# A change to a kernel

A Trainium2 kernel in Tile for eight cores. Each change is traced through the code before it is run; then its result is given, and at the end why.

## The inputs

From the reference program:

~~~python
D_MODEL = 1024
BATCH = 1
SEQ = 1024
DEPTH = 1
N_Q_HEADS = 16
N_KV_HEADS = 4
HEAD_DIM = 64
ROT_DIM = HEAD_DIM // 4
ROPE_THETA = 500000.0
WINDOW = 128
BLOCK = 128
CONV_DIM = D_MODEL
CONV_WIDTH = 31
D_FF = 4 * D_MODEL
N_BRANCH = 2
EPS = 1e-6
Q_W = N_Q_HEADS * HEAD_DIM
KV_W = N_KV_HEADS * HEAD_DIM
GATE_W = N_BRANCH * D_MODEL
IN_W = Q_W + 2 * KV_W + 2 * CONV_DIM + GATE_W
kernel_name = "hybrid_swa_sink_conformer_conv_gated_block"
_drawn_inputs = setup_float32
def setup_float32(seed: int = 0) -> dict:
    key = jax.random.key(0)
    ks = jax.random.split(key, 20)
    f32 = jnp.float32
    n = lambda k, shape, scale: jax.random.normal(k, shape, f32) * scale
    L = DEPTH
    return {
        "x": n(ks[0], (BATCH, SEQ, D_MODEL), 1.0),
        "norm1_g": 1.0 + n(ks[1], (L, D_MODEL), 0.02),
        "w_in": n(ks[2], (L, D_MODEL, IN_W), D_MODEL ** -0.5),
        "gate_b": n(ks[3], (L, GATE_W), 0.02),
        "q_norm_g": 1.0 + n(ks[4], (L, HEAD_DIM), 0.02),
        "k_norm_g": 1.0 + n(ks[5], (L, HEAD_DIM), 0.02),
        "sinks": n(ks[6], (L, N_Q_HEADS), 0.5),
        "w_attn_out": n(ks[7], (L, Q_W, D_MODEL), Q_W ** -0.5),
        "conv_w": n(ks[8], (L, CONV_WIDTH, CONV_DIM), CONV_WIDTH ** -0.5),
        "conv_b": n(ks[9], (L, CONV_DIM), 0.02),
        "conv_norm_g": 1.0 + n(ks[10], (L, CONV_DIM), 0.02),
        "conv_norm_b": n(ks[11], (L, CONV_DIM), 0.02),
        "w_conv_out": n(ks[12], (L, CONV_DIM, D_MODEL), CONV_DIM ** -0.5),
        "w_out": n(ks[13], (L, D_MODEL, D_MODEL), D_MODEL ** -0.5),
        "norm2_g": 1.0 + n(ks[14], (L, D_MODEL), 0.02),
        "w_up": n(ks[15], (L, D_MODEL, D_FF), D_MODEL ** -0.5),
        "w_down": n(ks[16], (L, D_FF, D_MODEL), D_FF ** -0.5),
    }
def setup_float32(seed=0):
    import zlib
    import numpy as np
    out = dict(_drawn_inputs(seed))
    spreads = {}
    factors = {'norm1_g': 6.23,
     'gate_b': 8.0,
     'q_norm_g': 8.0,
     'k_norm_g': 8.0,
     'sinks': 200.0,
     'conv_b': 15.528,
     'conv_norm_g': 79.833,
     'conv_norm_b': 76.433,
     'norm2_g': 8.784}
    for name, (base, spread) in spreads.items():
        noise = np.random.default_rng([zlib.crc32(name.encode()), seed]).standard_normal(out[name].shape)
        drawn = base * np.exp(spread * noise) if base else spread * noise
        out[name] = __import__('jax').numpy.asarray(drawn.astype(out[name].dtype))
    for name, factor in factors.items():
        out[name] = (out[name] * factor).astype(out[name].dtype)
    return out
def setup_inputs():
    return {k: jnp.asarray(v).astype(jnp.bfloat16) for k, v in setup_float32(0).items()}
~~~

## The kernel

This version passes the check below. Parts that the changes do not touch are left out, as marked.

~~~python
import functools
import numpy as np
import concourse.bass as bass
from concourse import mybir
from concourse.libnrt import (
    TRN2_NUM_CORES_PER_NODE,
    PhysicalAddress,
    get_dma_mask_from_physical,
    logical_to_physical_core_id,
)
from concourse.kernels.custom_comms.operand import DstId, remote_transfer
NODE = TRN2_NUM_CORES_PER_NODE
ALU = mybir.AluOpType
ACTF = mybir.ActivationFunctionType
BF = mybir.dt.bfloat16
F32 = mybir.dt.float32
I32 = mybir.dt.int32
EPS = 1e-6
SYNC = mybir.DependencyInfo(mybir.DependencyClass.Sync, mybir.DependencyReason.DATA)
NEG = -1.0e30
RING = 9
NARROW = (12, 13, 14, 15)
CHUNKS = (256, 256, 256, 256)
ALL8 = ("core_a", "core_b", "hbm")
def input_shard_spec():
    return {
        "x": (None, ALL8, None),
        "w_up": (None, None, "hbm"),
        "w_down": (None, "hbm", None),
    }
@functools.cache
def phys_map(par):
    return {
        logical_to_physical_core_id(lg, par, trn_type="TRN2"): lg for lg in range(NODE)
    }
@functools.cache
def inv_map(par):
    return {v: k for k, v in phys_map(par).items()}
def low_engines(mask, n):
    got = [e for e in range(16) if mask >> e & 1][:n]
    assert len(got) == n
    return sum(1 << e for e in got)
@functools.cache
def route(par, phys, r, n):
    lg = phys_map(par)[phys]
    pd = inv_map(par)[lg - lg % 8 + r]
    return pd, low_engines(get_dma_mask_from_physical(phys, pd), n)
@functools.cache
def n_arms():
    same = all(
        phys_map(0)[p] == phys_map(1)[p]
        and all(route(0, p, r, 8) == route(1, p, r, 8) for r in range(8))
        for p in range(NODE)
    )
    return NODE if same else 4 * NODE
def send(tc, cc, sem, src, dst_of, rank_of, n, arrivals=None):
    for arm in tc.SwitchCoreId([mybir.EngineType.Pool], n=n_arms()):
        rank = arm.logical % 8
        pd, mask = route(arm.node_id_4 & 1, arm.pa.phys, rank_of(rank), n)
        pa = PhysicalAddress.from_phys(pd)
        cc.remote_dma_fused(
            [
                remote_transfer(
                    dst_ids=[DstId(rid=pa.rid, pnc=pa.pnc)],
                    dma_engine_mask=mask,
                    remote_sem=sem.sem,
                    src=src,
                    dst=dst_of(rank),
                )
            ]
        )
        if arrivals is not None and rank == 0:
            cc.wait_inc(sem, arrivals[0], acquire=arrivals[1])
def rope_table():
    inv = 1.0 / (np.float32(500000.0) ** (np.arange(0, 16, 2, dtype=np.float32) / 16))
    pos = np.arange(1024, dtype=np.float32)
    ang = (pos[:, None] * inv[None, :].astype(np.float32)).astype(np.float32)
    c, s = np.cos(ang), np.sin(ang)
    t = np.zeros((8, 128, 34), np.float32)
    t[:, :, 0:16] = np.concatenate([c, c], 1).reshape(8, 128, 16)
    t[:, :, 16:32] = np.concatenate([-s, s], 1).reshape(8, 128, 16)
    t[1:, :, 32] = 1.0
    t[0, :, 33] = NEG
    return t
def bc(ap, shape):
    return ap.to_broadcast(shape)
def kernel(tc, ins, outs):
    nc = tc.nc
    ET = mybir.EngineType
    with (
        tc.sbuf_pool(name="cst", bufs=1) as cst,
        tc.sbuf_pool(name="wts", bufs=1) as wts,
        tc.sbuf_pool(name="act", bufs=1) as act,
        tc.psum_pool(name="psp", bufs=1) as psp,
        tc.manual_schedule(engines={ET.PE, ET.Activation, ET.DVE, ET.Pool}),
    ):
        emit(tc, nc, ins, outs[0][0], cst, wts, act, psp)
def emit(tc, nc, ins, out, cst, wts, act, psp):
    V, S, G, T = nc.vector, nc.scalar, nc.gpsimd, nc.tensor
    w_in = ins["w_in"][0].rearrange("(k p) f -> p k f", p=128)
    LNEXP, EXPTANH = "natural_log_exp_and_others", "exp_and_others"
    S.preload_act_table_set(LNEXP)
    def ps_f32(name):
        return psp.tile([128, 512], F32, name=name, tag="b", bufs=6)
    def ps_tr(name):
        return psp.tile([128, 8, 128], BF, name=name, tag="t", bufs=2)
    def flat(ap):
        return ap.rearrange("p i n -> p (i n)")
    x_sb = act.tile([128, 1024], BF, name="x_sb", tag="xs")
    nc.sync.dma_start(out=x_sb[:], in_=ins["x"][0])
    cvec = cst.tile([8, 5, 128], BF, name="cvec")
    def vec(i, nm, eng=G):
        eng.dma_start(
            out=cvec[:, i, :], in_=ins[nm][0].rearrange("(t p) -> t p", p=128)
        )
    vec(0, "norm1_g", nc.scalar)
    cw = cst.tile([32, 1024], BF, name="cw")
    V.memset(cw[:], 0.0)
    gqs = cst.tile([128, 64], BF, name="gqs")
    gks = cst.tile([128, 64], BF, name="gks")
    snk_b = cst.tile([128, 16], BF, name="snk_b")
    nc.scalar.dma_start(out=gks[:], in_=ins["k_norm_g"][0].partition_broadcast(128))
    ident = cst.tile([128, 128], BF, name="ident")
    warm = cst.tile([128, 128], BF, name="warm")
    V.memset(warm[:], 0.0)
    G.memset(ident[:], 1.0)
    G.affine_select(
        out=ident[:],
        in_=ident[:],
        compare_op=ALU.is_equal,
        fill=0.0,
# ... lines 132 to 135 left out
    hrecv = act.tile([128, 8, 32], BF, name="hrecv")
    kvr = act.tile([128, 772], BF, name="kvr")
    hTp = act.tile([128, 8, 128], BF, name="hTp")
    tgR = act.tile([128, 2, 4, 128], BF, name="tgR")
    hpart = act.tile([128, 8, 128], BF, name="hpart")
    prec = [act.tile([128, 512], BF, name=f"prec{c}") for c in range(2)]
    allo = [act.tile([128, 8, n], BF, name=f"allo{c}") for c, n in enumerate(CHUNKS)]
    glu = act.tile([128, 8, 164], BF, name="glu")
    with tc.collective(
        replica_groups=[list(range(8))],
        shared_outs=[hrecv[:], glu[:, 4:8, :], kvr[:], hpart[:], hTp[:], tgR[:]]
        + [p[:] for p in prec]
        + [a[:] for a in allo],
        sems=8 + len(CHUNKS),
    ) as cc:
        tab_d = nc.inline_tensor(rope_table(), name="rope_tab")
        tab = cst.tile([128, 34], F32, name="tab")
        pid = nc.gpsimd.partition_id()
        G.dma_start(
            out=tab[:],
            in_=tab_d[bass.ds(pid, 1), :, :].rearrange("a p f -> p (a f)"),
        )
        gbv = cst.tile([8, 128], BF, name="gbv")
        for b in range(2):
            G.dma_start(
                out=gbv[4 * b : 4 * b + 4, :],
                in_=ins["gate_b"][0, bass.ds(pid % 2 * 512 + b * 1024, 512)].rearrange(
                    "(t p) -> t p", p=128
                ),
            )
        sp_id = nc.sync.partition_id()
        sp_half = sp_id % 2 * 512
        in_flight = []
        def later(out, in_):
            return lambda: nc.sync.dma_start(out=out, in_=in_)
        small = [later(gqs[:], ins["q_norm_g"][0].partition_broadcast(128))]
        small.append(later(snk_b[:], ins["sinks"][0].partition_broadcast(128)))
        for i, nm in enumerate(("conv_b", "conv_norm_g", "conv_norm_b")):
            for a, o in enumerate((sp_half, 512 - sp_half)):
                src = ins[nm][0, bass.ds(o, 512)].rearrange("(t p) -> t p", p=128)
                small.append(later(cvec[4 * a : 4 * a + 4, 2 + i, :], src))
        src = ins["norm2_g"][0].rearrange("(t p) -> t p", p=128)
        small.append(later(cvec[:, 1, :], src))
        def queue(out, in_):
            d = nc.sync.dma_start(out=out, in_=in_)
            depth = 2 if len(in_flight) in NARROW else 3
            if len(in_flight) >= depth:
                tc.add_manual_dep(d.ins, in_flight[-depth].ins.name, SYNC)
            in_flight.append(d)
            if len(in_flight) > 2:
                for put in small[:2]:
                    put()
                del small[:2]
        def load(shape, name, src):
            w = wts.tile(shape, BF, name=name, tag="wa", bufs=RING)
            n = shape[1] // 2
            for a in range(2):
                queue(w[:, a * n : a * n + n, :], src[:, a * n : a * n + n, :])
            return w
        wg = []
        def load_gate(b, half):
            if not half:
                wg.append(
                    wts.tile([128, 8, 512], BF, name=f"wg{b}", tag="wa", bufs=RING)
                )
            c0 = 3584 + b * 1024 + half * 256
            queue(
                wg[b][:, :, half * 256 : half * 256 + 256],
                w_in[:, :, bass.ds(sp_half + c0, 256)],
            )
        wkv = load([128, 8, 512], "wkv", w_in[:, :, 1024:1536])
        for a, o in enumerate((sp_half, 512 - sp_half)):
            nc.sync.dma_start(
                out=cw[0:31, a * 512 : a * 512 + 512],
                in_=ins["conv_w"][0][:, bass.ds(o, 512)],
            )
        wq, wc = [], []
        for j in range(2):
            cs = slice(j * 512, (j + 1) * 512)
            wq.append(load([128, 8, 512], f"wq{j}", w_in[:, :, cs]))
            w = wts.tile([128, 8, 2, 256], BF, name=f"wc{j}", tag="wa", bufs=RING)
            for h in (1, 0):
                c0 = 1536 + h * 1024 + j * 256
                queue(w[:, :, h, :], w_in[:, :, bass.ds(sp_half + c0, 256)])
            wc.append(w)
        for b in range(2):
            for half in range(2):
                load_gate(b, half)
        mask = cst.tile([128, 256], F32, name="mask")
        G.memset(mask[:], 0.0)
        G.affine_select(
            out=mask[:, 0:128],
            in_=mask[:, 0:128],
            compare_op=ALU.is_ge,
# ... lines 230 to 234 left out
        G.affine_select(
            out=mask[:, 128:256],
            in_=mask[:, 128:256],
            compare_op=ALU.is_ge,
            fill=NEG,
            base=0,
            pattern=[[-1, 128]],
            channel_multiplier=1,
        )
        ones_d = cst.tile([128, 128], BF, name="ones_d")
        G.memset(ones_d[:], 1.0 / 1024)
        epst = cst.tile([128, 1], F32, name="epst")
        V.memset(epst[:], EPS)
        def rsqrt(o, i):
            S.activation(o, i, ACTF.Ln, bias=epst[:])
            S.activation(o, o, ACTF.Exp, scale=-0.5)
        kvo = act.tile([128, 772], BF, name="kvo")
        vo = kvo[:, 512:772].rearrange("p (h d) -> p h d", h=4)
        vr = kvr[:, 512:772].rearrange("p (h d) -> p h d", h=4)
        G.memset(vo[:, :, 64:65], 1.0)
        G.memset(glu[:, 0:4, 160:164], 0.0)
        gluP = act.tile([128, 4, 164], BF, name="gluP", tag="c3")
        G.memset(gluP[:, :, 0:32], 0.0)
        G.memset(gluP[:, :, 160:164], 0.0)
        def pair(r):
            return r ^ 1
        def after(r):
            return (r + 1) % 8
        def even(r):
            return r if r % 2 else (r + 2) % 8
        junk = act.tile([128, 1024], BF, name="n1_sq", tag="b2", bufs=3)
        ss1 = act.tile([128, 1], F32, name="ss1")
        rs1 = act.tile([128, 1], F32, name="rs1")
        S.activation(junk[:], x_sb[:], ACTF.Square, scale=1.0 / 32, accum_out=ss1[:])
        rsqrt(rs1[:], ss1[:])
        pw = psp.tile([128, 128], F32, name="pw", tag="t", bufs=2)
        def keep_warm(n):
            for _ in range(n):
                T.matmul(pw[:], lhsT=warm[:], rhs=warm[:], start=True, stop=True)
        keep_warm(24)
        ptx = psp.tile([128, 8, 128], BF, name="ptx", tag="b", bufs=6)
        for k in range(8):
            T.transpose(ptx[:, k, :], x_sb[:, k * 128 : (k + 1) * 128], ident[:])
        xT = act.tile([128, 8, 128], BF, name="xT")
        ptc = psp.tile([128, 8, 128], BF, name="ptc", tag="b", bufs=6)
        T.transpose(ptc[:, 0, 0:8], cvec[:, 0, :], ident[0:8, 0:8])
        cv = cst.tile([128, 6, 8], F32, name="cv")
        h_bf = act.tile([128, 1024], BF, name="h_bf", tag="b2", bufs=3)
        V.tensor_scalar(h_bf[:], x_sb[:], rs1[:], None, op0=ALU.mult)
        V.tensor_copy(cv[:, 0, :], ptc[:, 0, 0:8])
        hT = act.tile([128, 8, 128], BF, name="hT")
        pts = [ps_tr("pt_h0"), ps_tr("pt_h1")]
        for k in (0, 1, 2, 5, 6, 7, 3, 4):
            T.transpose(
                pts[k // 5][:, k, :], h_bf[:, k * 128 : (k + 1) * 128], ident[:]
            )
        V.tensor_tensor(
            hT[:, 0:5], pts[0][:, 0:5], bc(cv[:, 0, 0:5].unsqueeze(2), [128, 5, 128]),
            op=ALU.mult,
        )
        for k in range(5, 8):
            S.mul(hT[:, k, :], pts[1][:, k, :], cv[:, 0, k : k + 1])
        send(tc, cc, cc.sems[0], hT[:], lambda r: hTp[:], pair, 16)
        ptw = ps_tr("ptw")
        for i in range(8):
            T.transpose(
                ptw[:, i, 0:32], cw[:, i * 128 : (i + 1) * 128], ident[0:32, 0:32]
            )
        wT = cst.tile([128, 8, 32], F32, name="wT")
        S.mul(wT[:], ptw[:, :, 0:32], 0.5)
        i4 = cst.tile([128, 32], BF, name="i4")
        with nc.allow_low_precision("0/1 sum"):
            V.tensor_reduce(
                out=i4[:],
                in_=ident[:].rearrange("p (t c) -> p c t", t=4),
                axis=mybir.AxisListType.X,
                op=ALU.add,
            )
        w4 = cst.tile([128, 8, 4, 8], F32, name="w4")
        for t in range(4):
# ... lines 315 to 318 left out
                )
        d4 = wts.tile([128, 8, 32, 32], BF, name="d4", tag="d4")
        def taps(i, eng):
            eng.tensor_tensor(
                d4[:, i],
                bc(w4[:, i].rearrange("p q g -> p (q g)").unsqueeze(2), [128, 32, 32]),
                bc(i4[:].unsqueeze(1), [128, 32, 32]),
                op=ALU.mult,
            )
        for i in range(2, 4):
            taps(i, G)
        def proj(name, w):
            p = ps_f32(name)
            for k in range(8):
                T.matmul(
                    p[:],
                    lhsT=hT[:, k, :],
                    rhs=w[:, k, :],
                    start=(k == 0),
                    stop=(k == 7),
                )
            return p
        gqk = cst.tile([128, 20, 64], F32, name="gqk")
        V.tensor_copy(gqk[:, 16:20, :], bc(gks[:].unsqueeze(1), [128, 4, 64]))
        pkv = proj("pkv", wkv)
        T.transpose(ptc[:, 5, 0:8], gbv[:], ident[0:8, 0:8])
        qkf = act.tile([128, 20, 64], F32, name="qkf", tag="w5", bufs=2)
        qks = act.tile([128, 20, 64], F32, name="qks", tag="w5", bufs=2)
        qkb = act.tile([128, 20, 64], BF, name="qkb", tag="c1")
        ssq = act.tile([128, 20], F32, name="ssq")
        rsq = act.tile([128, 20], F32, name="rsq")
        ra = act.tile([128, 20, 16], F32, name="ra")
        rb = act.tile([128, 20, 16], F32, name="rb")
        kd = act.tile([128, 4, 2, 64], BF, name="kd")
        qT = act.tile([128, 8, 128], BF, name="qT")
        def qk_sq(p, h0, n):
            hs = slice(h0, h0 + n)
            pv = p[:, 0 : n * 64].rearrange("p (h d) -> p h d", d=64)
            S.activation(qks[:, hs, :], pv, ACTF.Square, scale=0.125)
        def qk_rms(p, h0, n):
            hs = slice(h0, h0 + n)
            V.reduce_sum(out=ssq[:, hs], in_=qks[:, hs, :], axis=mybir.AxisListType.X)
            rsqrt(rsq[:, hs], ssq[:, hs])
        def qk_scale(p, h0, n):
            hs = slice(h0, h0 + n)
            pv = p[:, 0 : n * 64].rearrange("p (h d) -> p h d", d=64)
            V.tensor_tensor(
                qkf[:, hs, :], pv, bc(rsq[:, hs].unsqueeze(2), [128, n, 64]), op=ALU.mult
            )
        def qk_rope(h0, n, E, parts=(0, 1)):
            for part in parts:
                (rope_a, rope_b)[part](slice(h0, h0 + n), n, E)
        def rope_a(hs, n, E):
            E.tensor_tensor(
                ra[:, hs, :], qkf[:, hs, 0:16], gqk[:, hs, 0:16], op=ALU.mult
            )
            E.tensor_tensor(qkb[:, hs, :], qkf[:, hs, :], gqk[:, hs, :], op=ALU.mult)
        def rope_b(hs, n, E):
            for a in range(2):
                E.tensor_tensor(
                    rb[:, hs, a * 8 : a * 8 + 8],
                    ra[:, hs, 8 - a * 8 : 16 - a * 8],
                    bc(tab[:, 16 + a * 8 : 24 + a * 8].unsqueeze(1), [128, n, 8]),
                    op=ALU.mult,
                )
            E.tensor_tensor(
                ra[:, hs, :],
                ra[:, hs, :],
                bc(tab[:, 0:16].unsqueeze(1), [128, n, 16]),
                op=ALU.mult,
            )
            E.tensor_tensor(qkb[:, hs, 0:16], ra[:, hs, :], rb[:, hs, :], op=ALU.add)
        snk = cst.tile([128, 16], F32, name="snk")
        tgO = act.tile([128, 2, 4, 128], BF, name="tgO")
        tgP = act.tile([128, 2, 4, 128], BF, name="tgP", tag="c2")
        def gates_mm(b, src, name, p=None, tiles=range(4)):
            p = p or ps_f32(f"pgt{name}{b}")
            for i in tiles:
                for k in range(8):
                    T.matmul(
                        p[:, i * 128 : (i + 1) * 128],
                        lhsT=wg[b][:, k, i * 128 : (i + 1) * 128],
                        rhs=src[:, k, :],
                        start=(k == 0),
                        stop=(k == 7),
                    )
            return p
        def gates_act(b, p, dst, tiles=range(4)):
            for i in tiles:
                S.activation(
                    dst[:, b, i, :],
                    p[:, i * 128 : (i + 1) * 128],
                    ACTF.Tanh,
                    bias=cv[:, 5, 4 * b + i : 4 * b + i + 1],
                    scale=0.5,
                )
        hsend = act.tile([128, 8, 32], BF, name="hsend")
        x4 = act.tile([128, 8, 4, 160], BF, name="x4", tag="x4")
        def conv_mm(c, src, name, p=None, hs=(1, 0)):
            p = p or ps_f32(f"pc{name}{c}")
            for h in hs:
                for i in range(2):
                    for k in range(8):
                        T.matmul(
                            p[:, h * 256 + i * 128 : h * 256 + (i + 1) * 128],
                            lhsT=wc[c][:, k, h, i * 128 : (i + 1) * 128],
                            rhs=src[:, k, :],
                            start=(k == 0),
                            stop=(k == 7),
                        )
            return p
        def conv_sig(name, p):
            sg = act.tile([128, 256], F32, name=f"sg{name}", tag="f2", bufs=4)
            S.activation(sg[:], p[:, 256:512], ACTF.Tanh, scale=0.5)
            return sg
        def conv_glu(dst, c, p, sg):
            V.scalar_tensor_tensor(
                dst[:, 2 * c : 2 * c + 2, 32:160],
                sg[:].rearrange("p (i n) -> p i n", i=2),
                1.0,
                p[:, 0:256].rearrange("p (i n) -> p i n", i=2),
                op0=ALU.add,
                op1=ALU.mult,
            )
        def spread(ts, lo, hi):
            v, s, g = V.tensor_copy, S.copy, G.tensor_copy
            on = ((v, v, v, v), (v, v, v, v), (s, s, s, g), (v, v, g, g))
            for t in range(4):
                for q in range(4):
                    a, b = max(lo - t, 0), min(hi - t, 160)
                    on[t][q](
                        x4[32 * t : 32 * t + 32, ts, q, a:b],
                        glu[32 * q : 32 * q + 32, ts, a + t : b + t],
                    )
        mx = act.tile([128, 16], F32, name="mx")
        ngm = act.tile([128, 16], F32, name="ngm")
        esk = act.tile([128, 16], F32, name="esk")
        den = act.tile([128, 16], F32, name="den")
        at = act.tile([128, 1024], BF, name="at", tag="b2", bufs=3)
        def scores_mm(g):
            pe, po = ps_f32(f"pse{g}"), ps_f32(f"pso{g}")
            for part, kk in ((1, kvo), (0, kvr)):
                for j in range(4):
                    h = 4 * g + j
                    rows = slice(64 * (j % 2), 64 * (j % 2) + 64)
                    p = po if j % 2 else pe
                    o = (j // 2) * 256 + part * 128
                    T.matmul(
                        p[:, o : o + 128],
                        lhsT=qT[rows, h // 2, :],
                        rhs=kk[rows, g * 128 : g * 128 + 128],
                        start=True,
                        stop=True,
                    )
            return pe, po
        def softmax(g, pe, po):
            sm, pb = softmax_v(g, pe, po)
            softmax_s(g, sm, pb)
            return pb
        def softmax_v(g, pe, po, mid=None):
            gs = slice(4 * g, 4 * g + 4)
            sm = act.tile([128, 4, 256], F32, name=f"sm{g}", tag="sm", bufs=2)
            pb = act.tile([128, 4, 256], BF, name=f"pb{g}", tag="pb", bufs=2)
            for j in range(4):
                if mid and j == 2:
                    mid()
                h = 4 * g + j
                p = po if j % 2 else pe
                o = (j // 2) * 256
                V.tensor_tensor_reduce(
                    sm[:, j, :],
                    p[:, o : o + 256],
                    mask[:],
                    1.0,
                    -3.0e38,
                    op0=ALU.add,
                    op1=ALU.max,
                    accum_out=mx[:, h : h + 1],
                )
            V.tensor_tensor(mx[:, gs], mx[:, gs], snk[:, gs], op=ALU.max)
            V.tensor_scalar(ngm[:, gs], mx[:, gs], -1.0, None, op0=ALU.mult)
            V.tensor_tensor(esk[:, gs], snk[:, gs], mx[:, gs], op=ALU.subtract)
            return sm, pb
        def softmax_s(g, sm, pb, heads=range(4)):
            gs = slice(4 * g, 4 * g + 4)
            for j in heads:
                h = 4 * g + j
                S.activation(pb[:, j, :], sm[:, j, :], ACTF.Exp, bias=ngm[:, h : h + 1])
            if 3 in heads:
                S.activation(esk[:, gs], esk[:, gs], ACTF.Exp)
        def probs_t(g, pb):
            pt = ps_tr(f"pt_p{g}")
            for j in range(4):
                for b in range(2):
                    T.transpose(
                        pt[:, 2 * j + b, :], pb[:, j, b * 128 : b * 128 + 128], ident[:]
                    )
            pT = act.tile([128, 8, 128], BF, name=f"pT{g}", tag="pT", bufs=2)
            V.tensor_copy(pT[:], pt[:])
            return pT
        def pv_mm(g, pT):
            pv = ps_f32(f"pv{g}")
            pvv = pv[:, 0:260].rearrange("p (h d) -> p h d", h=4)
            for j in range(4):
                for b, vv in ((0, vr), (1, vo)):
                    T.matmul(
                        pvv[:, j, :],
                        lhsT=pT[:, 2 * j + b, :],
                        rhs=vv[:, g, :],
                        start=(b == 0),
                        stop=(b == 1),
                    )
            return pvv
        def pv_out(g, pvv):
            gs = slice(4 * g, 4 * g + 4)
            V.tensor_tensor(den[:, gs], pvv[:, :, 64], esk[:, gs], op=ALU.add)
            V.reciprocal(den[:, gs], den[:, gs])
            V.tensor_tensor(
                at[:, g * 256 : g * 256 + 256].rearrange("p (h d) -> p h d", h=4),
                pvv[:, :, 0:64],
                bc(den[:, gs].unsqueeze(2), [128, 4, 64]),
                op=ALU.mult,
            )
        atT = act.tile([128, 8, 128], BF, name="atT", tag="c1")
        def at_trans(half):
            pt = ps_tr(f"pt_a{half}")
            for k in range(4 * half, 4 * half + 4):
                T.transpose(pt[:, k, :], at[:, k * 128 : (k + 1) * 128], ident[:])
            hf = slice(4 * half, 4 * half + 4)
            V.tensor_copy(atT[:, hf, :], pt[:, hf, :])
        y_bf = act.tile([128, 8, 128], BF, name="y_bf", tag="c3")
        y2 = act.tile([128, 8, 128], BF, name="y2", tag="b2", bufs=3)
        def q_trans(h0):
            pt = ps_tr(f"pt_q{h0}")
            for j in range(4):
                T.transpose(
                    pt[:, j, :],
                    qkb[:, h0 + 2 * j : h0 + 2 * j + 2, :].rearrange("p h d -> p (h d)"),
                    ident[:],
                )
            V.tensor_copy(qT[:, h0 // 2 : h0 // 2 + 4, :], pt[:, 0:4, :])
        def conv_square(half):
            hf = slice(half * 4, half * 4 + 4)
            V.tensor_tensor(y2[:, hf], y_bf[:, hf], y_bf[:, hf], op=ALU.mult)
        def conv_evac(half, py):
            for ii in range(4):
                i = half * 4 + ii
                S.activation(
                    y_bf[:, i, :],
                    py[:, ii * 128 : ii * 128 + 128],
                    ACTF.Identity,
                    bias=cv[:, 2, i : i + 1],
                )
        def conv_half(half, py=None, tiles=range(4), between=None):
            py = py or ps_f32(f"py{half}")
            for ii in tiles:
# ... lines 575 to 588 left out
        mu = act.tile([128, 128], F32, name="mu")
        var = act.tile([128, 128], F32, name="var")
        rstd = act.tile([128, 128], F32, name="rstd")
        yn = act.tile([128, 8, 128], F32, name="yn", tag="w5", bufs=2)
        zh = act.tile([128, 8, 128], F32, name="zh", tag="w5", bufs=2)
        th = act.tile([128, 8, 128], BF, name="th", tag="b2", bufs=3)
        yc = act.tile([128, 8, 128], BF, name="yc")
        def ln_stats():
# ... lines 597 to 606 left out
            V.tensor_copy(mu[:], pst[:, 0:128])
            V.tensor_tensor(var[:], mu[:], mu[:], op=ALU.mult)
            V.tensor_tensor(var[:], pst[:, 128:256], var[:], op=ALU.subtract)
            V.tensor_scalar(var[:], var[:], 0.0, None, op0=ALU.max)
            rsqrt(rstd[:], var[:])
            for h, E in enumerate((V, G)):
                hf = slice(h * 4, h * 4 + 4)
                E.tensor_tensor(
                    yn[:, hf],
# ... lines 616 to 619 left out
        def ln_scale(h, E):
            hf = slice(h * 4, h * 4 + 4)
            E.tensor_tensor(
                yn[:, hf], yn[:, hf], bc(rstd[:].unsqueeze(1), [128, 4, 128]), op=ALU.mult
            )
        def ln_b(tiles, E):
            for i in tiles:
                g, b = cv[:, 3, i : i + 1], cv[:, 4, i : i + 1]
                E.tensor_scalar(zh[:, i], yn[:, i], g, b, op0=ALU.mult, op1=ALU.add)
        def ln_c(hf):
            V.scalar_tensor_tensor(
                yc[:, hf], th[:, hf], 1.0, zh[:, hf], op0=ALU.add, op1=ALU.mult
            )
        qk_sq(pkv, 16, 4)
        qk_rms(pkv, 16, 4)
        V.tensor_scalar(cv[:, 5, :], ptc[:, 5, 0:8], 0.5, None, op0=ALU.mult)
        S.copy(vo[:, :, 0:64], pkv[:, 256:512].rearrange("p (h d) -> p h d", h=4))
        pq0 = proj("pq0", wq[0])
        qk_scale(pkv, 16, 4)
        qk_rope(16, 4, V)
        for a in range(2):
            V.tensor_copy(kd[:, :, a, :], qkb[:, 16:20, :])
        qk_sq(pq0, 0, 8)
        S.copy(xT[:], ptx[:])
        cc.wait_inc(cc.sems[0], 16, acquire=[hTp[:]])
        pco0 = conv_mm(0, hT, "o", hs=(1,))
        pt = ps_tr("pt_k")
        for g in range(4):
            T.transpose(pt[:, g, :], kd[:, g].rearrange("p a d -> p (a d)"), ident[:])
        S.copy(kvo[:, 0:512], flat(pt[:, 0:4, :]))
        send(tc, cc, cc.sems[1], kvo[:], lambda r: kvr[:], after, 8)
        pcp0 = conv_mm(0, hTp, "p", hs=(1,))
        V.tensor_scalar(
            gqk[:, 0:16, :],
            bc(gqs[:].unsqueeze(1), [128, 16, 64]),
            0.125,
            None,
            op0=ALU.mult,
        )
        qk_rms(pq0, 0, 8)
        taps(0, V)
        conv_mm(0, hT, "o", pco0, (0,))
        S.preload_act_table_set(EXPTANH)
        sgo = conv_sig("o0", pco0)
        conv_mm(0, hTp, "p", pcp0, (0,))
        sgp = conv_sig("p0", pcp0)
        S.preload_act_table_set(LNEXP)
        for i in range(1, 5):
            T.transpose(ptc[:, i, 0:8], cvec[:, i, :], ident[0:8, 0:8])
        qk_scale(pq0, 0, 8)
        qk_rope(0, 8, V)
        for i in (4, 5, 1):
            taps(i, G)
        conv_glu(glu, 0, pco0, sgo)
        conv_glu(gluP, 0, pcp0, sgp)
        spread(slice(0, 2), 32, 164)
        V.tensor_copy(cv[:, 1:3, :], ptc[:, 1:3, 0:8])
        V.tensor_scalar(cv[:, 3:5, :], ptc[:, 3:5, 0:8], 0.5, None, op0=ALU.mult)
        V.tensor_copy(snk[:], snk_b[:])
        V.tensor_scalar(
            mask[:, 0:128], mask[:, 0:128], tab[:, 33:34], None, op0=ALU.add
        )
        pq1 = proj("pq1", wq[1])
        q_trans(0)
        pcp1 = conv_mm(1, hTp, "p", hs=(1,))
        qk_sq(pq1, 8, 8)
        qk_rms(pq1, 8, 8)
        S.preload_act_table_set(EXPTANH)
        cc.wait_inc(cc.sems[1], 8, acquire=[kvr[:]])
        s0 = scores_mm(0)
        b0 = softmax_v(0, *s0)
        qk_scale(pq1, 8, 8)
        qk_rope(8, 8, G, (0,))
        s1 = scores_mm(1)
        conv_mm(1, hTp, "p", pcp1, (0,))
        softmax_s(0, *b0, range(2))
        sgp = conv_sig("p1", pcp1)
        softmax_s(0, *b0, range(2, 4))
        def partner_glu():
            conv_glu(gluP, 1, pcp1, sgp)
            V.tensor_copy(hsend[:, 0:4], gluP[:, :, 128:160])
        b1 = softmax_v(1, *s1, partner_glu)
        send(tc, cc, cc.sems[11], gluP[:], lambda r: glu[:, 4:8, :], pair, 16)
        send(tc, cc, cc.sems[2], hsend[:, 0:4], lambda r: hrecv[:, 0:4], even, 8)
        pco1 = conv_mm(1, hT, "o")
        sgo = conv_sig("o1", pco1)
        conv_glu(glu, 1, pco1, sgo)
        V.tensor_copy(hsend[:, 4:8], glu[:, 0:4, 128:160])
        qk_rope(8, 8, G, (1,))
        send(tc, cc, cc.sems[2], hsend[:, 4:8], lambda r: hrecv[:, 4:8], after, 8)
        softmax_s(1, *b1)
        pT0 = probs_t(0, b0[1])
        pgo0 = gates_mm(0, hT, "o")
        spread(slice(2, 4), 32, 164)
        v0 = pv_mm(0, pT0)
        q_trans(8)
        pgp0 = gates_mm(0, hTp, "p")
        cc.wait_inc(cc.sems[11], 16, acquire=[glu[:, 4:8, :]])
        spread(slice(4, 8), 32, 164)
        s2 = scores_mm(2)
        gates_act(0, pgo0, tgO)
        cc.wait_inc(cc.sems[2], 16, acquire=[hrecv[:]])
        V.tensor_scalar(glu[:, :, 0:32], hrecv[:], tab[:, 32:33], None, op0=ALU.mult)
        spread(slice(0, 8), 0, 32)
        taps(6, G)
        pT1 = probs_t(1, b1[1])
        pgp1 = gates_mm(1, hTp, "p")
        b2 = softmax_v(2, *s2)
        gates_act(0, pgp0, tgP)
        gates_act(1, pgp1, tgP)
        send(tc, cc, cc.sems[3], tgP[:], lambda r: tgR[:], pair, 16)
        gxT = act.tile([128, 8, 128], BF, name="gxT", tag="xs")
        G.tensor_tensor(
            gxT[:], xT[:], bc(cv[:, 1, :].unsqueeze(2), [128, 8, 128]), op=ALU.mult
        )
        softmax_s(2, *b2)
        pv_out(0, v0)
        py0 = conv_half(0, tiles=range(1))
        v1 = pv_mm(1, pT1)
        s3 = scores_mm(3)
        pv_out(1, v1)
        b3 = softmax_v(3, *s3)
        taps(7, V)
        conv_half(0, py0, range(1, 4))
        conv_evac(0, py0)
        softmax_s(3, *b3)
        S.preload_act_table_set(LNEXP)
        pT2 = probs_t(2, b2[1])
        conv_square(0)
        cg2 = cst.tile([128, 8], F32, name="cg2")
        V.tensor_scalar(cg2[:], cv[:, 1, :], 0.5, None, op0=ALU.mult)
        py1 = conv_half(1, tiles=range(1))
        pgo1 = gates_mm(1, hT, "o", tiles=range(1))
        conv_half(1, py1, tiles=range(1, 2))
        pT3 = probs_t(3, b3[1])
# ... lines 755 to 760 left out
        conv_square(1)
        gates_mm(1, hT, "o", pgo1, tiles=range(1, 2))
        at_trans(0)
        at_trans(1)
        ln_stats()
        gates_mm(1, hT, "o", pgo1, tiles=range(2, 4))
        S.preload_act_table_set(EXPTANH)
        ln_scale(1, G)
        ln_scale(0, V)
        ln_b(range(4), V)
        ln_b(range(6, 8), G)
        ln_b(range(4, 6), V)
        for hf in (slice(0, 2), slice(2, 4), slice(4, 6), slice(6, 8)):
            S.activation(th[:, hf], zh[:, hf], ACTF.Tanh)
        gates_act(1, pgo1, tgO)
        for hf in (slice(0, 4), slice(4, 6), slice(6, 8)):
            ln_c(hf)
        def sq_w(nm):
            src = ins[nm][0].rearrange("(k p) f -> p k f", p=128)
            return [
                load([128, 8, 512], f"{nm}{j}", src[:, :, bass.ds(o, 512)])
                for j, o in enumerate((sp_half, 512 - sp_half))
            ]
        wao = sq_w("w_attn_out")
        wco = []
        for j, o in enumerate((sp_half, 512 - sp_half)):
            w = wts.tile([128, 8, 512], BF, name=f"wco{j}", tag="wa", bufs=RING)
            for a, r in enumerate((sp_half, 512 - sp_half)):
                src = ins["w_conv_out"][0][bass.ds(r, 512), bass.ds(o, 512)]
                queue(
                    w[:, 4 * a : 4 * a + 4, :],
                    src.rearrange("(k p) f -> p k f", p=128),
                )
            wco.append(w)
        wo = []
        for j in range(2):
            w = wts.tile([128, 8, 512], BF, name=f"wo{j}", tag="wa", bufs=RING)
            for a, o in enumerate((sp_half, 512 - sp_half)):
                queue(
                    w[:, 4 * a : 4 * a + 4, :],
                    ins["w_out"][0][bass.ds(o, 512), j * 512 : j * 512 + 512].rearrange(
                        "(k p) f -> p k f", p=128
                    ),
                )
            wo.append(w)
        wu_src = ins["w_up"][0].rearrange("(k p) f -> p k f", p=128)
        wu = [
            load([128, 8, 512], f"wu{j}", wu_src[:, :, j * 512 : (j + 1) * 512])
            for j in range(4)
        ]
        wd_src = ins["w_down"][0].rearrange("(k p) f -> p k f", p=128)
        wd8 = wts.tile([128, 8, 1024], BF, name="wd8", tag="d4")
        for j in range(4):
            queue(wd8[:, 2 * j : 2 * j + 2, :], wd_src[:, 2 * j : 2 * j + 2, :])
        wdt = [
            load([128, 4, 1024], f"wd{j}", wd_src[:, 8 + 4 * j : 12 + 4 * j, :])
            for j in range(2)
        ]
        def wd_k(k, cs):
            if k >= 8:
                return wdt[k // 4 - 2][:, k % 4, cs]
            return wd8[:, k, cs]
        mrg = act.tile([128, 8, 128], BF, name="mrg", tag="b2", bufs=3)
        def branch_mm(br, j, p, tiles, ks=range(8), c0=0):
            w, src = ((wao, atT), (wco, yc))[br]
            for n, i in enumerate(tiles):
                for k in ks:
                    T.matmul(
                        p[:, c0 + n * 128 : c0 + n * 128 + 128],
                        lhsT=w[j][:, k, i * 128 : (i + 1) * 128],
                        rhs=src[:, k, :],
                        start=(k == 0),
                        stop=(k == 7),
                    )
        def branch_gate(br, j, p, a, n):
            mt = act.tile([128, n * 128], F32, name=f"m{br}{j}{a}", tag="f2", bufs=4)
            V.scalar_tensor_tensor(
                mt[:],
                flat((tgR if j else tgO)[:, br, a : a + n]),
                1.0,
                p[:, 0 : n * 128],
                op0=ALU.add,
                op1=ALU.mult,
            )
            return mt
# ... lines 846 to 850 left out
        for h in range(3):
            branch_mm(1, h // 2, pcs[h], (h % 2 * 2,), range(4))
        cc.wait_inc(cc.sems[3], 16, acquire=[tgR[:]])
        ma.append(branch_gate(0, 1, pas[1], 0, 4))
        for h in range(4):
# ... lines 856 to 865 left out
        x1 = act.tile([128, 1024], F32, name="x1", tag="w5", bufs=2)
        x1T = act.tile([128, 8, 128], BF, name="x1T", tag="b2", bufs=3)
        ss2 = act.tile([128, 1], F32, name="ss2")
        rs2 = act.tile([128, 1], F32, name="rs2")
        junk = act.tile([128, 1024], BF, name="junk2", tag="b2", bufs=3)
        hown = act.tile([128, 8, 128], BF, name="hown", tag="c2")
        po = [ps_f32(f"po{j}") for j in range(5)]
        def wo_mm(i, ks):
            o = i // 5 * 128
            for k in ks:
                T.matmul(
                    po[i % 5][:, o : o + 128],
                    lhsT=wo[i // 4][:, k, i % 4 * 128 : i % 4 * 128 + 128],
                    rhs=mrg[:, k, :],
                    start=(k == 0),
                    stop=(k == 7),
                )
        def h_own(i):
            o = i // 5 * 128
            V.scalar_tensor_tensor(
                hown[:, i, :],
                po[i % 5][:, o : o + 128],
                cg2[:, i : i + 1],
                gxT[:, i, :],
                op0=ALU.mult,
                op1=ALU.add,
            )
        def x1_t(j):
            n = 2 if j < 3 else 1
            two = slice(j, j + 6 if n > 1 else j + 1, 5)
            V.scalar_tensor_tensor(
                x1T[:, two],
                po[j][:, 0 : n * 128].rearrange("p (i n) -> p i n", i=n),
                0.5,
                xT[:, two],
                op0=ALU.mult,
                op1=ALU.add,
            )
# ... lines 904 to 916 left out
        def x1_own():
            pt = ps_tr("pt_x1")
            for k in range(8):
                T.transpose(pt[:, k, :], x1T[:, k, :], ident[:])
            S.activation(
                junk[:], flat(pt[:]), ACTF.Square, scale=1.0 / 32, accum_out=ss2[:]
            )
            V.tensor_scalar(rs2[:], ss2[:], EPS, None, op0=ALU.add)
            V.reciprocal(rs2[:], rs2[:])
            return flat(pt[:])
        u_all = act.tile([128, 2, 16, 128], BF, name="u_all", tag="x4")
        def up_mm(p, j, i, ks, hh):
            for k in ks:
                T.matmul(
                    p[:, i * 128 : (i + 1) * 128],
                    lhsT=wu[j][:, k, i * 128 : (i + 1) * 128],
                    rhs=hh[:, k, :],
                    start=(k == 0),
                    stop=(k == 7),
                )
        for ui, hh in enumerate((hown, hpart)):
            if ui == 1:
                cc.wait_inc(cc.sems[4], 16, acquire=[hpart[:]])
                ps = [None] * 4
            else:
# ... lines 942 to 945 left out
            for j in range(4):
# ... lines 947 to 949 left out
                ur = act.tile([128, 512], F32, name=f"ur{ui}{j}", tag="f2", bufs=4)
# ... lines 951 to 956 left out
        psend = act.tile([128, 2, 512], BF, name="psend", tag="c3")
# ... lines 958 to 978 left out
        c0 = 0
        for c, n in enumerate(CHUNKS):
# ... lines 981 to 990 left out
            if c0 % 512 == 0:
                h = c0 // 512
                cc.wait_inc(cc.sems[5 + h], 16, acquire=[prec[h][:]])
                c2 = slice(c0, c0 + 512)
                V.scalar_tensor_tensor(
                    x1[:, c2], prec[h][:], rs2[:], px1[:, c2], op0=ALU.mult, op1=ALU.add
                )
            o = act.tile([128, n], BF, name=f"o{c}")
# ... lines 999 to 1015 left out
~~~

## The check

Each version is built for the chip and then run in the instruction-level simulator with its race detector on. The run must end, and the outputs must be finite and agree with the reference within bounds. A version can fail by a data race, a semaphore race, a deadlock, NaN or inf, wrong values, a read of memory that it has not written, or a refusal by the build. The simulator fills memory that was never written with NaN and refuses most reads of bytes that still belong to an earlier tile. Tile gives a tile its slot at its first write; tiles of one tag take their slots in the order in which the code first writes them, while other ready work may be reordered; a deadlock over slots is found when the kernel is built. The race detector takes semaphore waits and drains, with what follows from them, as order. Queue order serves between TensorE's matmuls and transposes, except in the row-tile case below; on another engine it does not order a compute instruction's write after an earlier compute instruction's read, whatever the distance. It also counts as data races, when nothing orders them, two engines on one PSUM bank and 32-partition quadrant, reads included; two matmuls from different row tiles of one tiling mode into one bank and quadrant; and two Pool instructions in which different Q7 cores both read or both write the same 16 partitions, the cores being counted from each operand's start partition. A wait on an engine's compute instruction covers its earlier compute instructions. Most reads of SBUF or PSUM bytes last written under another tensor's name are refused, padding included.

## Change 1, to the kernel above

~~~diff
--- before.py
+++ after.py
@@ -19,7 +19,7 @@
 SYNC = mybir.DependencyInfo(mybir.DependencyClass.Sync, mybir.DependencyReason.DATA)
 NEG = -1.0e30
 RING = 9
-NARROW = (12, 13, 14, 15)
+NARROW = (9, 10, 11, 12)
 CHUNKS = (256, 256, 256, 256)
 ALL8 = ("core_a", "core_b", "hbm")
 def input_shard_spec():
@@ -203,21 +203,22 @@
                 wg[b][:, :, half * 256 : half * 256 + 256],
                 w_in[:, :, bass.ds(sp_half + c0, 256)],
             )
-        wkv = load([128, 8, 512], "wkv", w_in[:, :, 1024:1536])
+        def load_conv(j):
+            w = wts.tile([128, 8, 2, 256], BF, name=f"wc{j}", tag="wa", bufs=RING)
+            for h in (1, 0):
+                c0 = 1536 + h * 1024 + j * 256
+                queue(w[:, :, h, :], w_in[:, :, bass.ds(sp_half + c0, 256)])
+            return w
+        wc = [load_conv(0)]
         for a, o in enumerate((sp_half, 512 - sp_half)):
             nc.sync.dma_start(
                 out=cw[0:31, a * 512 : a * 512 + 512],
                 in_=ins["conv_w"][0][:, bass.ds(o, 512)],
             )
-        wq, wc = [], []
-        for j in range(2):
-            cs = slice(j * 512, (j + 1) * 512)
-            wq.append(load([128, 8, 512], f"wq{j}", w_in[:, :, cs]))
-            w = wts.tile([128, 8, 2, 256], BF, name=f"wc{j}", tag="wa", bufs=RING)
-            for h in (1, 0):
-                c0 = 1536 + h * 1024 + j * 256
-                queue(w[:, :, h, :], w_in[:, :, bass.ds(sp_half + c0, 256)])
-            wc.append(w)
+        wkv = load([128, 8, 512], "wkv", w_in[:, :, 1024:1536])
+        wq = [load([128, 8, 512], "wq0", w_in[:, :, 0:512])]
+        wc.append(load_conv(1))
+        wq.append(load([128, 8, 512], "wq1", w_in[:, :, 512:1024]))
         for b in range(2):
             for half in range(2):
                 load_gate(b, half)
@@ -241,6 +242,8 @@
             pattern=[[-1, 128]],
             channel_multiplier=1,
         )
+        mhalf = cst.tile([128, 8], F32, name="mhalf")
+        G.memset(mhalf[:], -0.5)
         ones_d = cst.tile([128, 128], BF, name="ones_d")
         G.memset(ones_d[:], 1.0 / 1024)
         epst = cst.tile([128, 1], F32, name="epst")
@@ -302,6 +305,7 @@
             )
         wT = cst.tile([128, 8, 32], F32, name="wT")
         S.mul(wT[:], ptw[:, :, 0:32], 0.5)
+        S.preload_act_table_set(EXPTANH)
         i4 = cst.tile([128, 32], BF, name="i4")
         with nc.allow_low_precision("0/1 sum"):
             V.tensor_reduce(
@@ -325,8 +329,7 @@
                 bc(i4[:].unsqueeze(1), [128, 32, 32]),
                 op=ALU.mult,
             )
-        for i in range(2, 4):
-            taps(i, G)
+        taps(2, G)
         def proj(name, w):
             p = ps_f32(name)
             for k in range(8):
@@ -340,8 +343,6 @@
             return p
         gqk = cst.tile([128, 20, 64], F32, name="gqk")
         V.tensor_copy(gqk[:, 16:20, :], bc(gks[:].unsqueeze(1), [128, 4, 64]))
-        pkv = proj("pkv", wkv)
-        T.transpose(ptc[:, 5, 0:8], gbv[:], ident[0:8, 0:8])
         qkf = act.tile([128, 20, 64], F32, name="qkf", tag="w5", bufs=2)
         qks = act.tile([128, 20, 64], F32, name="qks", tag="w5", bufs=2)
         qkb = act.tile([128, 20, 64], BF, name="qkb", tag="c1")
@@ -358,7 +359,8 @@
         def qk_rms(p, h0, n):
             hs = slice(h0, h0 + n)
             V.reduce_sum(out=ssq[:, hs], in_=qks[:, hs, :], axis=mybir.AxisListType.X)
-            rsqrt(rsq[:, hs], ssq[:, hs])
+            V.tensor_scalar(rsq[:, hs], ssq[:, hs], EPS, None, op0=ALU.add)
+            G.tensor_tensor(rsq[:, hs], rsq[:, hs], mhalf[:, 0:n], op=ALU.pow)
         def qk_scale(p, h0, n):
             hs = slice(h0, h0 + n)
             pv = p[:, 0 : n * 64].rearrange("p (h d) -> p h d", d=64)
@@ -630,25 +632,26 @@
             V.scalar_tensor_tensor(
                 yc[:, hf], th[:, hf], 1.0, zh[:, hf], op0=ALU.add, op1=ALU.mult
             )
+        pco0 = conv_mm(0, hT, "o")
+        sgo = conv_sig("o0", pco0)
+        conv_glu(glu, 0, pco0, sgo)
+        spread(slice(0, 2), 32, 164)
+        pkv = proj("pkv", wkv)
+        T.transpose(ptc[:, 5, 0:8], gbv[:], ident[0:8, 0:8])
         qk_sq(pkv, 16, 4)
         qk_rms(pkv, 16, 4)
+        taps(3, G)
         V.tensor_scalar(cv[:, 5, :], ptc[:, 5, 0:8], 0.5, None, op0=ALU.mult)
         S.copy(vo[:, :, 0:64], pkv[:, 256:512].rearrange("p (h d) -> p h d", h=4))
-        pq0 = proj("pq0", wq[0])
+        cc.wait_inc(cc.sems[0], 16, acquire=[hTp[:]])
+        pcp0 = conv_mm(0, hTp, "p")
+        S.copy(xT[:], ptx[:])
+        sgp = conv_sig("p0", pcp0)
         qk_scale(pkv, 16, 4)
         qk_rope(16, 4, V)
         for a in range(2):
             V.tensor_copy(kd[:, :, a, :], qkb[:, 16:20, :])
-        qk_sq(pq0, 0, 8)
-        S.copy(xT[:], ptx[:])
-        cc.wait_inc(cc.sems[0], 16, acquire=[hTp[:]])
-        pco0 = conv_mm(0, hT, "o", hs=(1,))
-        pt = ps_tr("pt_k")
-        for g in range(4):
-            T.transpose(pt[:, g, :], kd[:, g].rearrange("p a d -> p (a d)"), ident[:])
-        S.copy(kvo[:, 0:512], flat(pt[:, 0:4, :]))
-        send(tc, cc, cc.sems[1], kvo[:], lambda r: kvr[:], after, 8)
-        pcp0 = conv_mm(0, hTp, "p", hs=(1,))
+        conv_glu(gluP, 0, pcp0, sgp)
         V.tensor_scalar(
             gqk[:, 0:16, :],
             bc(gqs[:].unsqueeze(1), [128, 16, 64]),
@@ -656,78 +659,75 @@
             None,
             op0=ALU.mult,
         )
-        qk_rms(pq0, 0, 8)
-        taps(0, V)
-        conv_mm(0, hT, "o", pco0, (0,))
-        S.preload_act_table_set(EXPTANH)
-        sgo = conv_sig("o0", pco0)
-        conv_mm(0, hTp, "p", pcp0, (0,))
-        sgp = conv_sig("p0", pcp0)
-        S.preload_act_table_set(LNEXP)
+        taps(4, G)
+        pq0 = proj("pq0", wq[0])
+        qk_sq(pq0, 0, 8)
+        pt = ps_tr("pt_k")
+        for g in range(4):
+            T.transpose(pt[:, g, :], kd[:, g].rearrange("p a d -> p (a d)"), ident[:])
+        S.copy(kvo[:, 0:512], flat(pt[:, 0:4, :]))
+        send(tc, cc, cc.sems[1], kvo[:], lambda r: kvr[:], after, 8)
         for i in range(1, 5):
             T.transpose(ptc[:, i, 0:8], cvec[:, i, :], ident[0:8, 0:8])
+        qk_rms(pq0, 0, 8)
+        V.tensor_copy(cv[:, 1:3, :], ptc[:, 1:3, 0:8])
+        V.tensor_scalar(cv[:, 3:5, :], ptc[:, 3:5, 0:8], 0.5, None, op0=ALU.mult)
+        taps(5, G)
+        pcp1 = conv_mm(1, hTp, "p", hs=(1,))
+        pco1 = conv_mm(1, hT, "o", hs=(1,))
         qk_scale(pq0, 0, 8)
         qk_rope(0, 8, V)
-        for i in (4, 5, 1):
-            taps(i, G)
-        conv_glu(glu, 0, pco0, sgo)
-        conv_glu(gluP, 0, pcp0, sgp)
-        spread(slice(0, 2), 32, 164)
-        V.tensor_copy(cv[:, 1:3, :], ptc[:, 1:3, 0:8])
-        V.tensor_scalar(cv[:, 3:5, :], ptc[:, 3:5, 0:8], 0.5, None, op0=ALU.mult)
+        conv_mm(1, hTp, "p", pcp1, (0,))
+        sgp = conv_sig("p1", pcp1)
+        conv_glu(gluP, 1, pcp1, sgp)
+        V.tensor_copy(hsend[:, 0:4], gluP[:, :, 128:160])
+        send(tc, cc, cc.sems[11], gluP[:], lambda r: glu[:, 4:8, :], pair, 16)
+        send(tc, cc, cc.sems[2], hsend[:, 0:4], lambda r: hrecv[:, 0:4], even, 8)
+        conv_mm(1, hT, "o", pco1, (0,))
+        sgo = conv_sig("o1", pco1)
+        q_trans(0)
+        conv_glu(glu, 1, pco1, sgo)
+        V.tensor_copy(hsend[:, 4:8], glu[:, 0:4, 128:160])
+        send(tc, cc, cc.sems[2], hsend[:, 4:8], lambda r: hrecv[:, 4:8], after, 8)
         V.tensor_copy(snk[:], snk_b[:])
         V.tensor_scalar(
             mask[:, 0:128], mask[:, 0:128], tab[:, 33:34], None, op0=ALU.add
         )
-        pq1 = proj("pq1", wq[1])
-        q_trans(0)
-        pcp1 = conv_mm(1, hTp, "p", hs=(1,))
-        qk_sq(pq1, 8, 8)
-        qk_rms(pq1, 8, 8)
-        S.preload_act_table_set(EXPTANH)
         cc.wait_inc(cc.sems[1], 8, acquire=[kvr[:]])
         s0 = scores_mm(0)
+        s1 = scores_mm(1)
         b0 = softmax_v(0, *s0)
-        qk_scale(pq1, 8, 8)
-        qk_rope(8, 8, G, (0,))
-        s1 = scores_mm(1)
-        conv_mm(1, hTp, "p", pcp1, (0,))
-        softmax_s(0, *b0, range(2))
-        sgp = conv_sig("p1", pcp1)
-        softmax_s(0, *b0, range(2, 4))
-        def partner_glu():
-            conv_glu(gluP, 1, pcp1, sgp)
-            V.tensor_copy(hsend[:, 0:4], gluP[:, :, 128:160])
-        b1 = softmax_v(1, *s1, partner_glu)
-        send(tc, cc, cc.sems[11], gluP[:], lambda r: glu[:, 4:8, :], pair, 16)
-        send(tc, cc, cc.sems[2], hsend[:, 0:4], lambda r: hrecv[:, 0:4], even, 8)
-        pco1 = conv_mm(1, hT, "o")
-        sgo = conv_sig("o1", pco1)
-        conv_glu(glu, 1, pco1, sgo)
-        V.tensor_copy(hsend[:, 4:8], glu[:, 0:4, 128:160])
-        qk_rope(8, 8, G, (1,))
-        send(tc, cc, cc.sems[2], hsend[:, 4:8], lambda r: hrecv[:, 4:8], after, 8)
+        softmax_s(0, *b0)
+        pq1 = proj("pq1", wq[1])
+        qk_sq(pq1, 8, 8)
+        spread(slice(2, 4), 32, 164)
+        qk_rms(pq1, 8, 8)
+        def mid():
+            qk_scale(pq1, 8, 8)
+            qk_rope(8, 8, G)
+        b1 = softmax_v(1, *s1, mid)
         softmax_s(1, *b1)
+        taps(1, G)
+        pgo0 = gates_mm(0, hT, "o")
         pT0 = probs_t(0, b0[1])
-        pgo0 = gates_mm(0, hT, "o")
-        spread(slice(2, 4), 32, 164)
+        pgp0 = gates_mm(0, hTp, "p")
         v0 = pv_mm(0, pT0)
-        q_trans(8)
-        pgp0 = gates_mm(0, hTp, "p")
-        cc.wait_inc(cc.sems[11], 16, acquire=[glu[:, 4:8, :]])
-        spread(slice(4, 8), 32, 164)
-        s2 = scores_mm(2)
         gates_act(0, pgo0, tgO)
         cc.wait_inc(cc.sems[2], 16, acquire=[hrecv[:]])
         V.tensor_scalar(glu[:, :, 0:32], hrecv[:], tab[:, 32:33], None, op0=ALU.mult)
         spread(slice(0, 8), 0, 32)
-        taps(6, G)
+        taps(0, V)
         pT1 = probs_t(1, b1[1])
+        q_trans(8)
+        s2 = scores_mm(2)
         pgp1 = gates_mm(1, hTp, "p")
+        gates_act(0, pgp0, tgP)
+        cc.wait_inc(cc.sems[11], 16, acquire=[glu[:, 4:8, :]])
+        spread(slice(4, 8), 32, 164)
         b2 = softmax_v(2, *s2)
-        gates_act(0, pgp0, tgP)
         gates_act(1, pgp1, tgP)
         send(tc, cc, cc.sems[3], tgP[:], lambda r: tgR[:], pair, 16)
+        taps(6, G)
         gxT = act.tile([128, 8, 128], BF, name="gxT", tag="xs")
         G.tensor_tensor(
             gxT[:], xT[:], bc(cv[:, 1, :].unsqueeze(2), [128, 8, 128]), op=ALU.mult
~~~

### Trace

1. Hunks in order.
   - `NARROW` changes to `(9, 10, 11, 12)`, which sets the DMA queue depth only.
   - The loads are reordered to wc0, wkv, wq0, wc1, wq1 on tag `wa`.
   - `mhalf` [128, 8] F32 is new, filled by Pool.
   - `EXPTANH` is preloaded early.
   - `taps(2, G)` stays alone; `taps(3, G)` moves later.
   - `proj("pkv", wkv)` and the `ptc[:, 5]` transpose move down.
   - `qk_rms` uses a DVE add and a Pool `pow` instead of Ln/Exp.
   - The two large hunks reorder the conv products, projections, sends on `sems[1]`, `sems[2]`, `sems[11]`, the spreads, softmax and gates. The wait on `sems[11]` moves below the wait on `sems[2]`.

2. Loads. Before step `wao`, tag `wa` gets wc0, wkv, wq0, wc1, wq1, wg0, wg1, which is 7 of `RING = 9`. wao0 and wao1 fill 8 and 9, and wco0 is the tenth and needs one of these nine free. The last reader of wc0 is `conv_mm(0, hTp, "p")`, which comes well before. Each load still makes two `queue` calls, the wc halves as `h` 1 then 0. The calls number 14 in all for these tiles, as previously, so the `small` list drains. The dependency `in_flight[-depth]` always points backwards. No cycle follows.

3. New operand `mhalf`. `G.memset(mhalf[:], -0.5)` writes all 8 columns, and the read is `mhalf[:, 0:n]` with n = 4 for pkv and n = 8 for pq0 and pq1. `rsq` and `mhalf` are both SBUF tiles, which Pool may touch. The Trainium skill does not say whether Pool implements `pow`. `V.tensor_scalar(rsq[:, hs], ssq[:, hs], EPS, ...)` writes rsq before Pool reads it; ssq comes from `reduce_sum`. The value is (ssq + EPS) to the power -0.5, the same function as Ln then Exp. The printed lines give no ground for a refusal.

4. Activation tables. After the first `rsqrt` for `rs1`, the next Ln is inside `ln_stats` (partly left out), and `S.preload_act_table_set(LNEXP)` still stands before it, after `softmax_s(3, *b3)`. Between, only Tanh, Exp, Square, Copy and Identity run. Those suit `exp_and_others`.

5. PSUM tag `b`, six slots. First writes: ptx, ptc, pco0, pkv, pcp0, pq0 take six. pcp1 needs one free: ptx is read by `S.copy(xT[:], ptx[:])`, earlier on ScalarE, and pco0 is freed by `conv_glu(glu, 0, ...)`. pco1 takes another of those. pse0, pso0, pse1, pso1 need four: pkv frees after `S.copy(vo...)` and `qk_scale(pkv, ...)`, pcp0 after its `conv_glu`, pq0 after `qk_scale(pq0, ...)`, ptc after the two `cv` copies. All of these stand earlier and depend on no later PE instruction. pcp1 and pco1 are freed by the two `conv_glu` calls, leaving slots for pq1 and pgo0. pgp0 needs pse0, freed by `softmax_v(0)`, and pv0 uses pso0. s2 and pgp1 use three slots: pq1's, freed inside `mid`, and the pair freed by `softmax_v(1)`. Could `mid` stall on PE? It reads pq1, issued before it. No slot cycle appears.

6. Tag `t`, two slots: pt_k, pt_q0, pt_p0, pt_p1, pt_q8 follow one another. Each is evacuated by a ScalarE or DVE copy written right after its transposes. Tag `f2` has four slots for sgo0, sgp0, sgp1, sgo1, the same four as before. Tag `pb` has two: pb2 is written after pT1, while pb0 was consumed by pT0. This closes.

7. Semaphore counts and cross-core progress. `sems[2]` receives two sends of 8 engines, and the wait asks for 16. `sems[11]` receives one of 16 and is awaited at 16. All five sends (0, 1, 11, 2, 2) precede the waits on 1, 2 and 11, and wait 0 comes after send 0. No core waits for a message whose send stands behind a wait on its own answer.

8. The taps run once for each tile: 2, 3, 4, 5, 1, 0, 6, 7. `q_trans(8)` now follows `mid`, whose `qk_rope(8, 8, G)` does both parts, so qkb heads 8 to 15 are complete before it and before `scores_mm(2)`.

9. Moved wait on `sems[11]`. The sender runs `send(tc, cc, cc.sems[11], gluP[:], lambda r: glu[:, 4:8, :], pair, 16)`. gluP is [128, 4, 164] and is sent whole, so the partner's DMA writes glu tiles 4 to 7, columns 0 to 163. Columns 0 to 31 carry zeros from `G.memset(gluP[:, :, 0:32], 0.0)`. The receiver then fills the halo with `V.tensor_scalar(glu[:, :, 0:32], hrecv[:], ...)`, over all eight tiles. Tiles 4 to 7, columns 0 to 31, are therefore written twice: by the remote DMA and by DVE.

10. Order of those two writes. Previously `cc.wait_inc(cc.sems[11], 16, acquire=[glu[:, 4:8, :]])` stood before the `V.tensor_scalar`, so the arrival came first. Now the order is wait on `sems[2]`, `V.tensor_scalar`, `spread(slice(0, 8), 0, 32)`, and only later the wait on `sems[11]`. Does the `sems[2]` wait cover it? For core 2, `hrecv[:, 0:4]` comes from core 0 (`even(0)` = 2) and `hrecv[:, 4:8]` from core 1 (`after(1)` = 2), but the gluP data comes from core 3. Core 3 contributes nothing to that count, so the wait says nothing about its DMA.

11. Odd core 3: `hrecv[:, 0:4]` comes from itself and `hrecv[:, 4:8]` from core 2, its gluP partner. Core 2 issues the `sems[11]` send first, then the `sems[2]` one. The Trainium skill says that two DMAs on one queue are not ordered by issue and that only the full completion semaphore shows the data has landed. So even there nothing orders the writes. Could the `sems[1]` or `sems[0]` waits help? Both belong to earlier sends that carry other buffers.

12. Reads too: `spread(slice(0, 8), 0, 32)` with t = 0 takes a = 0, b = 32, so it reads glu columns 0 to 31 of tiles 4 to 7; with t = 3, a = 0, b = 29, columns 3 to 31. These reads are likewise unordered with the arriving zeros. If the DMA lands between the DVE write and these reads, the halo becomes zero; otherwise x4 happens to be right. The later `spread(slice(4, 8), 32, 164)` reads columns from 32 upward, after the wait, and is covered.

13. The move of `spread(slice(2, 4), 32, 164)` is harmless: it reads glu tiles 2 and 3, which `conv_glu(glu, 1, pco1, sgo)` writes, and columns 160 to 163 from the Pool memset. The parts left out of `conv_half` decide nothing here.

14. Weighing: slots, counts, tables and new operands close. The unordered pair is DVE's write (and the spread reads) of `glu[:, 4:8, 0:32]` against the partner's remote write of the same bytes, because the covering wait now follows them. No schedule supplies the missing order, and a wrong halo is only a possible consequence. The forecast is a data race report on glu.

Verdict before the run: it fails with a data race (chance of passing: 7 in 100).

### Result

The version failed with a data race.

~~~text
concourse.bass_interp.WorkerRaceCondition: Worker process crashed during simulation: 1 (exit code 1), 3 (exit code 1), 8 (exit code 1)
Worker 1 raised bass_rust.RaceCondition: Multi-core race on glu_135: prior op issued by core 1, current op issued by core 0 (detected on core 0)
WRITE(glu_135) without proper synchronization with prior op WRITE(glu_135) that updates collective_11_88 to 16, but this WRITE only waited on collective_11_88 >= 0.
Prior Instruction I-1563 :  PL RemoteDMAHostgenTriggerAnt wait:S[monotonic_255]>=R[Pool_monotonic_255_cnt] out=[dt.bfloat16@glu_135_set+656:[[1312, 128], [1, 656]]] in=[dt.bfloat16@gluP_197_set:[[656, 128], [1, 656]]] local_sem_update=SyncUpdate(sync_type='semaphore', id=136, ant_name='DMAHOSTGEN3_88', update_mode='sem-add-imm', update_value=16, update_reg=None) dma_engine_masks=[65535] alu_ops=[0] n_srcs=[1] n_dsts=[1] dst_core_ids=[4] dst_routing_ids=[0] dst_write_sems=[112] dst_write_sem_names=['collective_11_88'] src_core_ids=[256] src_read_sems=[256] src_read_sem_names=['']  layer=timed_k [cut]
Current Instruction I-3301 : DVE TensorScalarPtr wait:S[DMAHOSTGEN0_88]>=16 out=[dt.bfloat16@glu_135_set:[[1312, 128], [164, 8], [1, 32]]] in=[dt.bfloat16@hrecv_124_set:[[256, 128], [1, 256]], dt.float32@tab_139_set+32:[[34, 128], [1, 1]]] op0=AluOpType.mult reverse0=False op1=AluOpType.bypass reverse1=False apply_transpose=False is_tensor_scalar_addr=False is_scalar_tensor_tensor=False is_tensor_tensor_scan=False negate_second_output=False  update:S[DVE_88]++1 layer=timed_kernel
Prior Instruction Traceback:
File "kernel.py", line 97, in kernel
emit(tc, nc, ins, outs[0][0], cst, wts, act, psp)
File "kernel.py", line 684, in emit
send(tc, cc, cc.sems[11], gluP[:], lambda r: glu[:, 4:8, :], pair, 16)
File "kernel.py", line 61, in send
cc.remote_dma_fused(
~~~

## Trying a fix

Step 10 found it: `collective_11_88` is `cc.sems[11]`, I-1563 the partner's send of `gluP` to `glu[:, 4:8, :]`, and I-3301 the DVE write of `glu[:, :, 0:32]`. That write needs the count 16, so the declaration must precede it.

~~~diff
--- before.py
+++ after.py
@@ -714,4 +714,5 @@
         v0 = pv_mm(0, pT0)
         gates_act(0, pgo0, tgO)
+        cc.wait_inc(cc.sems[11], 16, acquire=[glu[:, 4:8, :]])
         cc.wait_inc(cc.sems[2], 16, acquire=[hrecv[:]])
         V.tensor_scalar(glu[:, :, 0:32], hrecv[:], tab[:, 32:33], None, op0=ALU.mult)
@@ -723,5 +724,4 @@
         pgp1 = gates_mm(1, hTp, "p")
         gates_act(0, pgp0, tgP)
-        cc.wait_inc(cc.sems[11], 16, acquire=[glu[:, 4:8, :]])
         spread(slice(4, 8), 32, 164)
         b2 = softmax_v(2, *s2)
~~~

The DVE write of `glu[:, :, 0:32]` then waits for 16 on `cc.sems[11]`, and both later spreads follow that arrival. Each core's send on `cc.sems[11]` stands before any work that needs this wait, so no circular wait arises. Counts and slots stay as they were. The remaining risk is a second fault hidden by this stop, such as a Pool race or wrong values after the reordering. Chance of passing: 87 in 100.

The patched version passed the check.

The run confirms that declaring the wait on `cc.sems[11]` before the halo write removes the race, and the check finds no second fault behind it; the patched version was not run on a chip. The patch cures the fault. It gives up letting the halo write and `spread(slice(0, 8), 0, 32)` run before the partner's data lands. Since one DVE write covers all eight tiles, tiles 0 to 3 wait too.

## Why change 1 failed

`cc.wait_inc` holds no engine by default: this core's later accesses of its `acquire=` buffers wait for the count. Before the change its place above the halo write protected that write and the halo spread.

A chip can be harmed too: `gluP[:, :, 0:32]` is memset to 0.0, so a late arrival can erase the halo before the spread reads it. On the reported core 0 both writes give zero, because only `t[1:, :, 32]` is set to 1.0 and core 0's factor stays 0. On cores 1 to 7 such an arrival would lose the halo values of tiles 4 to 7. No run showed that loss; the Trainium skill's page on DMA says that only the full semaphore increment shows the data has landed.

The trace in hindsight. The forecast was right, and by the right cause: steps 9 and 10 decided it, by seeing that the partner's zeros cover columns 0 to 31 and that `sems[2]` counts other senders. Their example, core 2, holds.

Step 4 does not name the four `S.mul` calls after the `rs1` rsqrt, three into `hT` and one into `wT`; the printed code does not show which function they run as. It also leans on `ln_stats`, partly left out. Step 13 is false in "columns 160 to 163": `b = min(hi - t, 160)`, so with t = 3 the slice `a + t : b + t` is 32:163, and the spread reads columns 160 to 162 of the memset but never column 163. Its conclusion stands. Step 3 left `pow` open; the patched version keeps that code, so the build and simulator accept it, which settles nothing about a chip.

To carry over. When a `wait_inc` is moved later, list every read and write of its `acquire=` buffer that now stands above it, including writes of a wider slice that overlap the incoming bytes, and check whether any wait that still covers those accesses counts that same transfer, or counts something that happens only after that transfer has landed.
